# A change to a kernel

A Trainium2 kernel in raw Bass. Each change is traced through the code before it is run; then its result is given, and at the end why.

## The inputs

From the reference program:

~~~python
D_MODEL = 1024
BATCH = 1
SEQ = 1024
DEPTH = 1
N_MIXERS = 3
CHUNK = 64
Q_BLOCK = 128
RMS_EPS = 1e-6
LN_EPS = 1e-5
CONV_WIDTH = D_MODEL
CONV_K = 31
FOX_HEAD_DIM = 64
FOX_HEADS = D_MODEL // FOX_HEAD_DIM
FOX_WIDTH = FOX_HEADS * FOX_HEAD_DIM
SSM_WIDTH = D_MODEL
SSM_GROUP = 16
SSM_GROUPS = SSM_WIDTH // SSM_GROUP
SSM_STATE = 64
DT_MIN = 1e-3
DT_MAX = 1e-1
N_CONV_LAYERS = len(range(0, DEPTH, N_MIXERS))
N_FOX_LAYERS = len(range(1, DEPTH, N_MIXERS))
N_SSM_LAYERS = len(range(2, DEPTH, N_MIXERS))
kernel_name = "interleaved_conv_fox_s5_trunk"
~~~

The reference program's inputs, by name, type and shape:

~~~text
x: float32 [1, 1024, 1024]
norm_g: float32 [1, 1024]
a_w_in: float32 [1, 1024, 3072]
a_conv_w: float32 [1, 31, 1024]
a_conv_b: float32 [1, 1024]
a_ln_g: float32 [1, 1024]
a_ln_b: float32 [1, 1024]
a_w_out: float32 [1, 1024, 1024]
b_w_in: float32 [0, 1024, 4112]
b_f_bias: float32 [0, 16]
b_q_norm: float32 [0, 64]
b_k_norm: float32 [0, 64]
b_w_out: float32 [0, 1024, 1024]
c_w_in: float32 [0, 1024, 2048]
c_log_dt: float32 [0, 64]
c_a_re: float32 [0, 64, 64]
c_a_im: float32 [0, 64, 64]
c_b_re: float32 [0, 64, 64, 16]
c_b_im: float32 [0, 64, 64, 16]
c_c_re: float32 [0, 64, 16, 64]
c_c_im: float32 [0, 64, 16, 64]
c_d: float32 [0, 1024]
c_w_glu: float32 [0, 1024, 1024]
c_b_glu: float32 [0, 1024]
c_w_out: float32 [0, 1024, 1024]
~~~

## The kernel

This version passes the check below. Parts that the changes do not touch are left out, as marked.

~~~python
from contextlib import ExitStack
import concourse.bass as bass
from concourse import mybir
F32 = mybir.dt.float32
F32R = mybir.dt.float32r
U16 = mybir.dt.uint16
ALU = mybir.AluOpType
ACT = mybir.ActivationFunctionType
P = 128
HALF = 512
RMS_EPS = 1e-6
LN_EPS = 1e-5
STAGES = [("ab", 0), ("ab", 1), ("ab", 2), ("ab", 3), ("ab", 4), ("ab", 5), ("ab", 6), ("ab", 7),
          ("g", 0), ("g", 1), ("g", 2), ("g", 3), ("g", 4), ("g", 5), ("g", 6), ("g", 7)]
POOL_TILES = (1, 4)
VECTOR_TILES = (0, 2, 3, 5, 6, 7)
CHAINS = ("odd", "before", "sum")
ROUNDS = [(chain, k) for k in range(1, 16) for chain in CHAINS if (chain, k) != ("before", 15)]
SUM_LAG = 2
LAGGED = [(chain, k - SUM_LAG * (chain == "sum")) for k in range(1, 16 + SUM_LAG) for chain in CHAINS
          if 0 < k - SUM_LAG * (chain == "sum") < 15 + (chain != "before")]
LAGGED.insert(LAGGED.index(("odd", 15)) + 2, ("y_odd", 0))
SHARED_TILE = 7
POOL_TAPS = 11
SHARED = [step for step in LAGGED if step[0] == "odd" or step[0] == "sum" and step[1] < 15]
# ... lines 26 to 36 stand in the diff
POOL_SCALES = {0: (1, 3, 5, 7), 1: (1, 3)}
STEPS_BY = {2: (0, 0, 0), 3: (0, 0, 12), 4: (12, 12, 29), 5: (29, 35, 41),
            6: (41, 41, 59), 7: (59, 65, 71), 8: (71, 71, 87), 9: (87, 94, 100),
            10: (100, 100, 118), 11: (118, 124, 130), 12: (130, 130, 148), 13: (148, 154, 161),
            14: (161, 161, 177), 15: (177, 184, 190), 16: (190, 190, 208), 17: (208, 208, 225),
            18: (225, 225, 243), 19: (243, 243, 262), 20: (262, 262, 272), 21: (272, 272, 272),
            22: (272, 272, 272), 23: (272, 272, 272)}
FIRSTS_BY = {2: (0, 3), 3: (0, 3), 4: (3, 3), 5: (3, 3),
             6: (5, 6), 7: (6, 6), 8: (6, 6), 9: (8, 9),
             10: (9, 9), 11: (9, 9), 12: (11, 12), 13: (12, 12),
             14: (12, 12), 15: (12, 15), 16: (15, 15), 17: (15, 15),
             18: (16, 18), 19: (18, 18), 20: (18, 18), 21: (18, 18),
             22: (18, 18), 23: (18, 18)}
FIRST_AFTER = (0, 0, 0, 14, 14, 16, 35, 36, 38, 52, 53, 55, 74, 75, 77, 93, 94, 94)
# ... lines 51 to 73 left out
W_OP = {op: n + 1 for n, op in enumerate(W_OPS)}
# ... lines 75 to 81 left out
POST = {post: n + 1 for n, post in enumerate(POSTS)}
# ... lines 83 to 90 left out
def gated_conv_layer(nc, x, x_t, w_in, w_out, per_channel, identity, out):
    T, D = x.shape
    NT, KC = T // P, D // P
    HT = (per_channel.shape[1] // KC - 4) // 2
    PAD = HT - 1
    NH = T // HALF
    TPH = HALF // P
    UNITS = [m for kind, j in STAGES for m in ([("b", j), ("a", j)] if kind == "ab" else [("g", j)])]
    NU = len(UNITS)
    PART = {"a": 0, "b": 1, "g": 2}
    Q = HALF // 2
    STEPS = [(j, *step) for j in VECTOR_TILES
             for step in (SHARED if j == SHARED_TILE else [*LAGGED, ("less", 0), ("y_even", 0)])]
    STEP = {step: n + 1 for n, step in enumerate(STEPS)}
    STEP_END = {j: STEP[j, "y_even", 0] for j in VECTOR_TILES}
    FIRSTS = [(j, chain) for j in VECTOR_TILES for chain in CHAINS]
    FIRST = {first: n + 1 for n, first in enumerate(FIRSTS)}
    SUMS = [(j, *step) for j in POOL_TILES for step in [*ROUNDS, ("less", 0), ("y_odd", 0), ("y_even", 0)]]
    SUMS += [(SHARED_TILE, "before", k) for k in range(1, POOL_TAPS)]
    SUM = {step: n + 1 for n, step in enumerate(SUMS)}
    SUM_END = {j: SUM[j, "y_even", 0] for j in POOL_TILES}
    PRODUCTS = [(j, chain, k) for j in POOL_TILES
                for chain, k in [*((chain, 0) for chain in CHAINS), *ROUNDS]]
    PRODUCTS += [(SHARED_TILE, "before", k) for k in range(POOL_TAPS)]
    PRODUCT = {product: n + 1 for n, product in enumerate(PRODUCTS)}
    PRODUCT_END = {j: PRODUCT[j, "sum", HT - 1] for j in POOL_TILES}
    SLOTTED = [product for product in PRODUCTS if product[2] > 0 or product[0] == SHARED_TILE]
    SUM[SHARED_TILE, "before", 0] = SUM[SHARED_TILE, "before", 1]
    ctx = ExitStack()
    with ctx:
        def sb(name, shape, dt=F32, into=ctx):
            return into.enter_context(nc.sbuf_tensor(name, shape, dt))
        def sem(name):
            return ctx.enter_context(nc.semaphore(name))
        nat = sb("nat", [P, NT, D])
        x_hi = sb("x_hi", [P, KC, T], F32R)
        x_lo = sb("x_lo", [P, KC, T], F32R)
        sgate = sb("sgate", [P, KC, T])
        raw = sb("raw", [P, 2, KC * P])
        chan = sb("chan", [P, KC * (2 * HT + 4)])
        ident = sb("ident", [P, P])
        ones = sb("ones", [P, P])
        mean_sq = sb("mean_sq", [P, NT])
        rms = sb("rms", [P, NT])
        half_neg = sb("half_neg", [P, NT])
        stats = sb("stats", [P, NT, KC // 2, 6])
        mean_var = sb("mean_var", [P, NT, 2])
        var_eps = sb("var_eps", [P, NT])
        rstd = sb("rstd", [P, NT])
# ... lines 140 to 144 left out
        sig = sb("sig", [P, 2, HALF])
        first = ExitStack()
        with first:
            w_hi = sb("w_hi", [P, 3, KC, P], F32R, first)
            w_lo = sb("w_lo", [P, 3, KC, P], F32R, first)
            u = sb("u", [P, 4, 3, PAD + HALF], F32, first)
            prod = sb("prod", [P, 4, HALF], F32, first)
            rows = sb("rows", [P, NT, 2 * P], F32, first)
            odd_sum = sb("odd_sum", [P, HALF], F32, first)
            pool_before = sb("pool_before", [P, 1 + HALF], F32, first)
            pconv = sb("pconv", [P, 2, HALF], F32, first)
# ... lines 156 to 158 left out
        for slot in (3, 0, 1, 2):
            if slot == 0:
                spare = sb("spare", [P, 2, KC * P])
            wb[slot] = [sb(f"wb_{part}{slot}", [P, CK, HALF], F32R) for part in ("hi", "lo")]
        raw_late = sb("raw_late", [P, KC * P])
        acc = ctx.enter_context(nc.psum_tensor("acc", [P, 4, HALF], F32))
        mm = ctx.enter_context(nc.psum_tensor("mm", [P, 4, HALF], F32))
# ... lines 166 to 168 left out
        xt_in = [[sem(f"xt_in{h}{k}") for k in range(KC)] for h in range(NH)]
        x_in = [sem(f"x_in{t}") for t in range(NT)]
        raw_in = [sem(f"raw_in{i}") for i in range(2)]
        x_sq_in = [sem(f"x_sq_in{t}") for t in range(NT)]
# ... lines 173 to 195 left out
        whi_ready = sem("whi_ready")
        w3lo_ready = sem("w3lo_ready")
        wlo_ready = sem("wlo_ready")
        unit_ready = {k: sem(f"{k}_ready") for k in "abg"}
        g_read = sem("g_read")
        sig_ready = sem("sig_ready")
        u_ready = sem("u_ready")
        taps_ready = sem("taps_ready")
        both_ready = sem("both_ready")
        firsts_ready = sem("firsts_ready")
        steps_done = sem("steps_done")
        prod_ready = sem("prod_ready")
# ... lines 208 to 215 stand in the diff
        rstd_ready = sem("rstd_ready")
        mean_spread = sem("mean_spread")
        rstd_spread = sem("rstd_spread")
        rstd_copied = sem("rstd_copied")
        y_centred = sem("y_centred")
        z_dve = sem("z_dve")
        z_pool = sem("z_pool")
        actv_ready = sem("actv_ready")
        v_ready = sem("v_ready")
        vhi_ready = sem("vhi_ready")
        vlo_ready = sem("vlo_ready")
        spare_in = [sem(f"spare_in{i}") for i in range(2)]
        wo_in = [[sem(f"wo_in{which}{i}") for i in range(2)] for which in "ab"]
        wb_hi = sem("wb_hi")
        wb_done = sem("wb_done")
        wb_late = sem("wb_late")
        vsum_ready = sem("vsum_ready")
        product_ready = sem("product_ready")
        post_done = sem("post_done")
        y_out = sem("y_out")
        def half_order(m):
            return HALF_ORDER.get(m, (0, 1))
        PASSES = [(0, 1), (1, 1), (0, 0), (1, 0), (2, 0), (3, 0), (2, 1), (3, 1)]
        PASSES += [(m, h) for m in range(4, NU) for h in half_order(m)]
# ... lines 240 to 247 stand in the diff
            TURN[job] = TURN[LATE[n % 2]]
        GATED = [("gated", k, h) for h in range(NH) for k in range(KC)]
        FREE = [bank for bank in range(4) if bank not in (TURN[LATE[0]], TURN[LATE[1]])]
        for n, job in enumerate(GATED):
            TURN[job] = FREE[n % 2]
        BANK, EARLIER, LAST = TURN, {}, {}
# ... lines 254 to 262 stand in the diff
        Z_COUNT.update({kh: n + 1 for n, kh in enumerate(DVE_SCALES)})
        LEFT = [BANK[LATE[2]], BANK[LATE[3]]]
        def y_half(k, h):
            return nat[:, k, :].rearrange("p (s n) -> p s n", s=2)[:, :, Q * h:Q * (h + 1)]
        def by_parity(columns):
            return columns.rearrange("p (s q) -> p s q", s=2)
        def y_part(j, parity):
            return nat[:, j, parity * HALF:(parity + 1) * HALF]
        def norm_spread(h, what):
            return acc[:, 2 * h + what, :]
        def rstd_row(h):
            return rows[:, 2 * h:2 * h + 2, :].rearrange("p t c -> p (t c)")
        def w_raw(which, i):
            if i == 0:
                return raw[:, "ba".index(which), :]
# ... lines 278 to 290 left out
        def product_bank(b, q):
            if b == 6 and q >= TPH - 1:
                return acc[:, q - TPH + 1, 0:HALF // 2]
# ... lines 294 to 300 left out
        def piece_columns(b, q):
            if b == 6 and q >= TPH - 1:
                return slice(HALF // 2 * (q - TPH + 1), HALF // 2 * (q - TPH + 2))
            return slice(0, HALF)
# ... lines 305 to 308 left out
        def out_part(part, t, cols=slice(0, HALF)):
            row, n = TPH * (part[0] == "2") + t, int(part[1]) - 1
            return nat[:, row, n * HALF + cols.start:n * HALF + cols.stop]
        def bank(job):
            return mm[:, BANK[job], :]
        def release(job):
            what, n, h = job
            if what == "unit":
                kind, j = UNITS[n]
                if kind == "b" and (j, h) in RAW_ORDER:
                    return sig_scaled, 3 * RAW_ORDER.index((j, h)) + 1
                if kind == "b":
                    return sig_ready, arrival(j, h) - len(RAW_ORDER)
# ... lines 322 to 329 stand in the diff
                pe.wait_ge(*release(EARLIER[job]))
        def arrival(j, h):
            return NH * j + 1 + half_order(UNITS.index(("a", j))).index(h)
        def col_order(h, k):
            return KC * (1 - h) + k
        def rms_count(t):
            return ROW_ORDER.index(t) + 1 if t >= TPH else TPH + 1 + (t == TPH - 1)
        def rms_spread(h):
            return acc[:, 3 - h, :]
        def first_columns(part):
            return slice(part * KC * P // 2, (part + 1) * KC * P // 2)
        def first_ks(part):
            return slice(part * KC // 2, (part + 1) * KC // 2)
        def nth(kind, m):
            return sum(k == kind for k, _ in UNITS[:m + 1])
        def chain_in(j, chain, k):
            lane, first = {"before": (0, k + 1), "odd": (1, k), "sum": (2, k)}[chain]
            return u[:, j % 4, lane, first:first + HALF]
        def tap(j, chain, k):
            return {"before": w_odd, "odd": w_even, "sum": w_sum}[chain][:, j, k:k + 1]
        def first_k(j, chain):
            return POOL_TAPS if (j, chain) == (SHARED_TILE, "before") else 0
        def bias(j, chain):
            return {"before": 0.0, "odd": conv_b[:, j:j + 1], "sum": bias_twice[:, j:j + 1]}[chain]
        def chain_use(j, chain):
            return 3 * VECTOR_TILES.index(j) + CHAINS.index(chain)
# ... lines 356 to 359 left out
        def pool_sum(chain):
            return pool_before[:, 1:1 + HALF] if chain == "before" else pconv[:, 1 if chain == "odd" else 0, :]
        def terms(hi1, lo1, hi2, lo2):
            return ((hi1, hi2), (hi1, lo2), (lo1, hi2))
        def half(h):
            return slice(h * HALF, (h + 1) * HALF)
        def diag(i):
            return sgate[:, i, 0:P]
        def words(columns):
            return columns.bitcast(U16).rearrange("p (n s) -> p n s", s=2)
        def words_of_rows(side):
            return rows[:, :, side * P:(side + 1) * P].bitcast(U16).rearrange("p t (c s) -> p t c s", s=2)
        def planes():
            return sgate[:, KC - 2, :].bitcast(U16)
        def crossed():
            return sgate[:, KC - 1, :].bitcast(U16).rearrange("p (b c) -> p b c", c=P)
        def wait_lo(engine, h, k):
            engine.wait_ge(xlo_pool, col_order(h, k) + 1)
        block = ctx.enter_context(nc.Block())
        @block.sync
        def _(sp):
            def load_rows(t):
                sp.dma_start(sgate[:, t, :], x[t * P:(t + 1) * P, :]).then_inc(x_sq_in[t], 16)
            def load_columns(h, k):
                sp.dma_start(nat[:, k, half(h)], x_t[h, k]).then_inc(xt_in[h][k], 16)
            def load_weights(m):
                kind, j = UNITS[m]
                sp.dma_start(raw[:, m % 2, :], w_in[PART[kind], j]).then_inc(raw_in[m % 2], 16)
            def cross(j):
# ... lines 389 to 396 stand in the diff
                cols = first_columns(part)
                sp.dma_start(raw[:, m, cols], w_in[PART[kind], j, :, cols]).then_inc(w_first_in[i], 16)
            for k in range(KC):
                for i in PIECES_BEFORE.get(k, ()):
                    load_first_weights(i)
                load_columns(1, k)
            sp.dma_start(ident[:], identity).then_inc(ident_in, 16)
            for k in range(KC):
                for t in ROWS_BEFORE.get(k, ()):
                    load_rows(t)
                load_columns(0, k)
                if k == 5:
                    sp.wait_ge(w_first_lo, 3)
                    load_weights(2)
                    sp.dma_start(chan[:, KC:], per_channel[:, KC:]).then_inc(chan_in, 16)
            for t in range(TPH):
                load_rows(t)
                if t == 2:
                    sp.wait_ge(w_first_lo, 4)
                    load_weights(3)
            for m in range(4, NU):
                if m == 5:
                    sp.wait_ge(w3lo_ready, 1)
                else:
                    sp.wait_ge(wlo_ready, max(m - 4, 1))
                load_weights(m)
                if m in CROSS_AFTER:
                    cross(CROSS_AFTER[m])
            def load_w_out(which, i, n, kp):
                sp.dma_start(w_raw(which, i).rearrange("p (k n) -> p k n", k=2),
                             w_out[n, 2 * kp + i]).then_inc(wo_in["ab".index(which)][i], 16)
            def load_x(h):
                for t in range(TPH * h, TPH * (h + 1)):
                    sp.wait_ge(actv_ready, KC + t + 1)
                    sp.dma_start(nat[:, t, :], x[t * P:(t + 1) * P, :]).then_inc(x_in[t], 16)
            def store(part, t, cols=slice(0, HALF)):
                row, n = TPH * (part[0] == "2") + t, int(part[1]) - 1
                sp.dma_start(out[row * P:(row + 1) * P, n * HALF + cols.start:n * HALF + cols.stop],
# ... lines 435 to 440 stand in the diff
            sp.wait_ge(sums_done, len(SUMS))
            load_w_out("b", 1, 0, 0)
            load_w_out("a", 1, 0, 1)
            for i in range(2):
                sp.wait_ge(wb_done, W_OP["lo", 0, i])
                load_w_out("b", i, 1, 0)
            for i in range(2):
                sp.wait_ge(wb_done, W_OP["lo", 1, i])
                load_w_out("a", i, 1, 1)
            for i in range(2):
                sp.wait_ge(wb_done, W_OP["22-12", 2, i])
                load_w_out("b", i, 0, 0)
            sp.wait_ge(unit_ready["g"], NH * KC)
            for i in range(2):
                sp.dma_start(spare[:, i, :].rearrange("p (k n) -> p k n", k=2), w_out[0, 2 + i]).then_inc(spare_in[i], 16)
            load_x(0)
            load_x(1)
            for i in range(2):
                sp.wait_ge(wb_late, W_BY_VECTOR["+11", 4, i])
                load_w_out("b", i, 1, 0)
            for i in range(2):
                sp.wait_ge(wb_done, W_OP["lo", 4, i])
                load_w_out("a", i, 0, 0)
            for q in range(TPH):
                sp.wait_ge(post_done, POST[0, "11", q])
                store("11", q)
            for i in range(2):
                sp.wait_ge(wb_done, W_OP["12-11", 5, i])
                load_w_out("a", i, 1, 1)
            for q in range(TPH):
                sp.wait_ge(post_done, POST[4, "21", q])
                store("21", q)
            for q in range(TPH):
                sp.wait_ge(post_done, POST[5, "22", q])
                store("22", q)
            for q in range(TPH + 1):
                sp.wait_ge(post_done, POST[6, "12", q])
                store("12", min(q, TPH - 1), piece_columns(6, q))
            sp.wait_ge(y_out, 16 * (NH * NT + 1))
        @block.tensor
        def _(pe):
            def spread_rms(h):
                if h == 1:
# ... lines 484 to 488 left out
                    ins = nc.tensor.matmul(spread, ones_r[:], diags[:, 1, :, :], start=False, stop=True)
                else:
                    for i in range(TPH):
                        pe.wait_ge(diag_ready, i + 1)
                        ins = nc.tensor.matmul(rms_spread(0)[:, i * P:(i + 1) * P], ones[:], diag(i), start=True, stop=True)
                ins.then_inc(rms_all_ready, 1)
            def unit_terms(m, h, k):
                for i, (w, xx) in enumerate(terms(w_hi, w_lo, x_hi, x_lo)):
                    ins = nc.tensor.matmul(bank(("unit", m, h)), w[:, m % 3, k, :], xx[:, k, half(h)],
                                           start=(k == 0 and i == 0), stop=(k == KC - 1 and i == 2))
                if k == KC - 1:
                    ins.then_inc(unit_ready[UNITS[m][0]], 1)
            def raw_term(m, h, k, i):
                piece = FIRST_PIECES.index((m, k // (KC // 2))) + 1
# ... lines 503 to 511 left out
                return nc.tensor.matmul(bank(("unit", m, h)), w[:, m, k, :], xx[:, k, half(h)],
                                        start=(k == 0 and i == 0), stop=(k == KC - 1 and i == 2))
            def project_raw(h):
# ... lines 515 to 517 left out
                for k in range(2 if h == 1 else 0, KC):
                    for m in range(2):
                        for i in range(3):
                            ins = raw_term(m, h, k, i)
                        if k == KC - 1:
                            ins.then_inc(unit_ready[UNITS[m][0]], 1)
                    if (h, k) == SPREAD_AT[1]:
                        spread_rms(1)
            def project(m, h):
                if m == 3:
                    pe.wait_ge(w3lo_ready, 1)
                elif m == 2:
                    pe.wait_ge(w2lo_half_ready, 1)
                else:
                    pe.wait_ge(wlo_ready, m - 2)
                wait_bank(pe, ("unit", m, h))
# ... lines 534 to 542 stand in the diff
                        spread_rms(0)
                    if (m, h, k) in MEAN_SPREAD_AT:
                        spread_mean(MEAN_SPREAD_AT[m, h, k])
# ... lines 546 to 562 stand in the diff
                    ins = nc.tensor.matmul(norm_spread(h, 0)[:, i * P:(i + 1) * P],
                                           mean_var[:, TPH * h + i, 0:1].to_broadcast([P, P]), ident[:],
                                           start=True, stop=True)
                ins.then_inc(mean_spread, 1)
            def spread_rstd(h):
                pe.wait_ge(rstd_ready, h + 1)
                for i in range(TPH):
                    t = TPH * h + i
                    ins = nc.tensor.matmul(norm_spread(h, 1)[:, i * P:(i + 1) * P],
                                           rstd[:, t:t + 1].to_broadcast([P, P]), ident[:], start=True, stop=True)
                ins.then_inc(rstd_spread, 1)
            def product_terms(b, q, k):
                k0, h = V_SLOT[b]
                rows = slice(h * HALF + min(q, TPH - 1) * P, h * HALF + (min(q, TPH - 1) + 1) * P)
                for i, (v, w) in enumerate(terms(x_hi, x_lo, *wb[b % 4])):
                    ins = nc.tensor.matmul(product_bank(b, q), v[:, k0 + k, rows], w[:, k, piece_columns(b, q)],
# ... lines 579 to 581 left out
                if k == CK - 1:
                    ins.then_inc(product_ready, 1)
# ... lines 584 to 589 left out
            def read_norm(h, what):
                if what == 0:
# ... lines 592 to 624 left out
        def _(act):
# ... lines 626 to 630 left out
            def split_raw(h, k):
                act.wait_ge(xt_in[h][k], 16)
                nc.scalar.activation(x_hi[:, k, half(h)], nat[:, k, half(h)], ACT.Copy,
                                     scale=norm_g[:, k:k + 1]).then_inc(xhi_raw, 1)
            def split_first(i):
                m, part = FIRST_PIECES[i]
                act.wait_ge(w_first_in[i], 16)
                nc.scalar.activation(w_hi[:, m, first_ks(part), :].rearrange("p k n -> p (k n)"),
                                     raw[:, m, first_columns(part)], ACT.Copy).then_inc(w_first_hi, 1)
            def rms_diagonal(t):
                act.wait_ge(ident_in, 16)
                act.wait_ge(rms_ready, rms_count(t))
                nc.scalar.activation(diag(t), ident[:], ACT.Copy, scale=rms[:, t:t + 1]).then_inc(diag_ready, 1)
            def copy_rms(h):
                act.wait_ge(rms_all_ready, NH - h)
                nc.scalar.activation(pconv[:, h, :], rms_spread(h), ACT.Copy).then_inc(rms_copied, 1)
            def sigmoid_scaled(j, h):
                done = 3 * RAW_ORDER.index((j, h))
                act.wait_ge(sig_scaled, done + 1)
                nc.scalar.activation(sig[:, h, :], sig[:, h, :], ACT.Sigmoid).then_inc(sig_scaled, 1)
            def split_x(h, k):
                act.wait_ge(hn_ready, col_order(h, k) + 1)
                act.wait_ge(unit_ready["a"], arrival(1 - h, h))
                nc.scalar.activation(x_hi[:, k, half(h)], nat[:, k, half(h)], ACT.Copy).then_inc(xhi_ready, 1)
            def split_w(m):
                act.wait_ge(raw_in[m % 2], 16 * (m // 2))
                if m >= 3:
                    count_used(m - 3)
                nc.scalar.activation(w_hi[:, m % 3, :, :].rearrange("p k n -> p (k n)"), raw[:, m % 2, :],
                                     ACT.Copy).then_inc(whi_ready, 1)
            def count_used(m):
                kind, _ = UNITS[m]
                act.wait_ge(unit_ready[kind], NH * nth(kind, m))
            def read_unit(m, h):
                kind, j = UNITS[m]
                act.wait_ge(unit_ready[kind], arrival(j, h) if kind == "b" else NH * (nth(kind, m) - 1) + h + 1)
                if kind == "b":
                    if j >= 1:
                        act.wait_ge(u_ready, arrival(j - 1, h))
                    nc.scalar.activation(sig[:, h, :], bank(("unit", m, h)), ACT.Sigmoid).then_inc(sig_ready, 1)
                else:
                    nc.scalar.activation(sgate[:, j, h * HALF:(h + 1) * HALF], bank(("unit", m, h)),
                                         ACT.Silu).then_inc(g_read, 1)
            def first_tap(n):
                j, chain = FIRSTS[n]
                act.wait_ge(u_ready, NH * (j + 1))
# ... lines 677 to 679 left out
                if 2 <= use < 4:
                    act.wait_ge(hn_ready, NH * KC)
                elif use >= 4:
                    i, c = divmod(use - 4, len(CHAINS))
                    act.wait_ge(steps_done, last_step_on(VECTOR_TILES[i], CHAINS[c]))
# ... lines 685 to 687 left out
            def product(n):
                j, chain, k = PRODUCTS[n]
                if k == 0:
                    act.wait_ge(u_ready, NH * (j + 1))
                    if chain == "sum":
                        act.wait_ge(both_ready, j + 1)
                    if j == POOL_TILES[-1]:
                        act.wait_ge(sums_done, SUM_END[POOL_TILES[POOL_TILES.index(j) - 1]])
                    dst = pool_sum(chain)
                if k > 0 or j == SHARED_TILE:
                    slot = SLOTTED.index((j, chain, k))
                    if slot >= 4:
                        act.wait_ge(sums_done, SUM[SLOTTED[slot - 4]])
# ... lines 701 to 714 stand in the diff
                elif b in (1, 6):
                    act.wait_ge(wo_in[0][i], 16 if b == 1 else 64)
                elif b == 4:
                    act.wait_ge(wb_late, W_BY_VECTOR["+11", 4, i])
                else:
                    act.wait_ge(wb_done, W_OP[{2: "22-12", 3: "21-", 5: "12-11"}[b], b, i])
                if b == 3:
                    count_used(NU - 1)
                if b > 3:
                    act.wait_ge(product_ready, product_count(b - 4, TPH - 1))
                nc.scalar.activation(w_pair(b, i)[0], w_source(b, i), ACT.Copy).then_inc(wb_hi, 1)
            def split_words(j):
                if j in STEP_END:
                    act.wait_ge(steps_done, STEP_END[j])
                else:
                    act.wait_ge(sums_done, SUM_END[j])
                for i in range(2):
                    nc.scalar.activation(
                        planes()[:, i * T:(i + 1) * T].rearrange("p (h s q) -> p h s q", h=NH, s=2),
                        words(nat[:, j, :])[:, :, i].rearrange("p (s h q) -> p h s q", h=NH, s=2),
                        ACT.Copy).then_inc(planes_ready, 1)
            def join_words(j):
                n = CONV_ORDER.index(j)
                pair, side = divmod(n, 2)
                act.wait_ge(planes_in, 16 * (n + 1))
                if pair:
# ... lines 741 to 747 stand in the diff
            def act_norm(k, h):
                act.wait_ge(z_pool if k in POOL_SCALES[h] else z_dve, Z_COUNT[k, h])
                wait_bank(act, ("gated", k, h))
                nc.scalar.activation(by_parity(bank(("gated", k, h))), y_half(k, h), ACT.Silu, scale=ln_g[:, k:k + 1],
                                     bias=ln_b[:, k:k + 1]).then_inc(actv_ready, 1)
            def split_v(b, k):
                if b in V_SUM:
                    act.wait_ge(vsum_ready, vsum_count(b, k))
                else:
                    k0, h = V_SOURCE[b]
                    act.wait_ge(v_ready, KC * h + k0 + k + 1)
                if b in (2, 3):
                    count_used(NU - 1)
                if b > 3:
                    act.wait_ge(product_ready, product_count(b - 4, TPH - 1))
                nc.scalar.activation(v_pair(b, k)[0], v_raw(b, k), ACT.Copy).then_inc(vhi_ready, 1)
# ... lines 764 to 777 left out
            split_w(2)
# ... lines 779 to 787 left out
            split_w(3)
# ... lines 789 to 796 left out
            sigmoid_scaled(0, 0)
            split_x(1, 6)
            split_x(1, 7)
            sigmoid_scaled(1, 0)
            split_w(4)
            act.wait_ge(chan_in, 16)
            for n in range(2):
                first_tap(n)
            for k in range(KC):
                split_x(0, k)
            read_unit(2, 1)
# ... lines 808 to 814 stand in the diff
                        if begun < FIRSTS_BY[m][i] and (made == PRODUCTS_BY[m][i] or FIRST_AFTER[begun] <= made):
                            first_tap(begun)
                            begun += 1
                        else:
                            product(made)
                            made += 1
                    if (m, h) == (NU - 3, 1):
# ... lines 822 to 838 stand in the diff
                            split_v(0, k)
                        act_norm(6, 0)
                        act_norm(7, 0)
                    if UNITS[m][0] != "a" and m > 2:
                        read_unit(m, h)
                    if m == NU - 3 and h == 1:
                        split_w_out(0, 1)
                        for i in range(2):
                            split_w_out(1, i)
                    if (m, h) in ROWS_AT:
                        join_words(ROWS_AT[m, h])
                    if (m, h) in CROSS_AT:
                        split_words(CROSS_AT[m, h])
            assert made == len(PRODUCTS) and begun == len(FIRSTS)
            for k in range(2):
                act_norm(k, 1)
# ... lines 855 to 858 left out
            for k in range(2, KC):
                act_norm(k, 1)
# ... lines 861 to 876 left out
        def _(dve):
# ... lines 878 to 884 left out
            def rms_diagonal(t):
# ... lines 886 to 888 left out
                nc.vector.tensor_scalar(diags[:, 0, i, :], ident[:], rms[:, t:t + 1], None,
                                        ALU.mult).then_inc(diag_hi_ready, 1)
                dve.wait_ge(diag_hi_ready, i + 1)
                nc.vector.scalar_tensor_tensor(diags[:, 1, i, :], ident[:], rms[:, t:t + 1],
                                               diags[:, 0, i, :].bitcast(F32), ALU.mult,
                                               ALU.subtract).then_inc(diag_lo_ready, 1)
            def make_hn(h, k):
                if k == 0:
                    dve.wait_ge(rms_copied, NH - h)
                dve.wait_ge(xt_in[h][k], 16)
                nc.vector.scalar_tensor_tensor(nat[:, k, half(h)], nat[:, k, half(h)], norm_g[:, k:k + 1],
                                               rms_spread(h), ALU.mult, ALU.mult).then_inc(hn_ready, 1)
            def split_raw(h, k):
                dve.wait_ge(xhi_raw, col_order(h, k) + 1)
                nc.vector.scalar_tensor_tensor(x_lo[:, k, half(h)], nat[:, k, half(h)], norm_g[:, k:k + 1],
# ... lines 904 to 917 left out
            def scale_gate(j, h):
                dve.wait_ge(unit_ready["b"], arrival(j, h))
                dve.wait_ge(rms_copied, NH - h)
                if j:
                    dve.wait_ge(u_ready, arrival(j - 1, h))
                nc.vector.tensor_tensor(sig[:, h, :], bank(("unit", 2 * j, h)), pconv[:, h, :],
                                        ALU.mult).then_inc(sig_scaled, 1)
            def conv_in_raw(j, h):
                dve.wait_ge(sig_scaled, 3 * RAW_ORDER.index((j, h)) + 2)
                nc.vector.tensor_tensor(sig[:, h, :], rms_spread(h), sig[:, h, :], ALU.mult).then_inc(sig_scaled, 1)
                conv_in(2 * j + 1, h)
            def conv_in(m, h):
                _, j = UNITS[m]
                dve.wait_ge(unit_ready["a"], arrival(j, h))
                if (j, h) in RAW_ORDER:
                    dve.wait_ge(sig_scaled, 3 * RAW_ORDER.index((j, h)) + 3)
                else:
                    dve.wait_ge(sig_ready, arrival(j, h) - len(RAW_ORDER))
                if j >= 4:
                    if j - 4 in STEP_END:
                        dve.wait_ge(steps_done, STEP[j - 4, "sum", HT - 1])
                    else:
                        dve.wait_ge(prod_ready, PRODUCT_END[j - 4])
                nc.vector.tensor_tensor(u[:, j % 4, 0:2, PAD + h * Q:PAD + (h + 1) * Q],
                                        bank(("unit", m, h)).rearrange("p (s q) -> p s q", q=Q),
                                        sig[:, h, :].rearrange("p (s q) -> p s q", q=Q), ALU.mult).then_inc(u_ready, 1)
            def step(n):
                j, chain, k = STEPS[n]
                if chain == "less":
                    dve.wait_ge(steps_done, STEP[j, "sum", HT - 1])
                    ins = nc.vector.tensor_tensor(y_part(j, 0), chain_bank(j, "sum"), odd_sum[:], ALU.subtract)
                elif chain == "y_odd":
                    dve.wait_ge(steps_done, STEP[j, "odd", HT - 1])
                    dve.wait_ge(steps_done, STEP[(j, "merge", 0) if j == SHARED_TILE else (j, "before", HT - 2)])
                    if j == VECTOR_TILES[0]:
                        dve.wait_ge(xlo_pool, NH * KC)
                    ins = nc.vector.tensor_tensor(y_part(j, 1), chain_bank(j, "before"), odd_sum[:], ALU.add)
                elif chain == "merge":
                    dve.wait_ge(steps_done, STEP[j, "before", HT - 2])
                    dve.wait_ge(sums_done, SUM[j, "before", POOL_TAPS - 1])
                    ins = nc.vector.tensor_tensor(chain_bank(j, "before"), chain_bank(j, "before"),
                                                  pool_sum("before"), ALU.add)
                elif chain == "y_even":
                    dve.wait_ge(steps_done, STEP[j, "less", 0])
                    ins = nc.vector.tensor_tensor(y_part(j, 0)[:, 1:HALF], y_part(j, 0)[:, 1:HALF],
                                                  chain_bank(j, "before")[:, 0:HALF - 1], ALU.subtract)
                else:
                    if k == first_k(j, chain) + 1:
                        dve.wait_ge(firsts_ready, FIRST[j, chain])
                    else:
                        dve.wait_ge(steps_done, STEP[j, chain, k - 1])
                    dst = chain_bank(j, chain)
                    if (chain, k) == ("odd", HT - 1):
                        dst = odd_sum[:]
                    ins = nc.vector.scalar_tensor_tensor(dst, chain_in(j, chain, k), tap(j, chain, k),
# ... lines 973 to 980 stand in the diff
                dve.wait_ge(stats_ready, NT * (KC // 2 - 1) + TPH * (h + 1))
                for t in range(TPH * h, TPH * (h + 1)):
                    nc.vector.bn_aggr(mean_var[:, t, :],
                                      stats[:, t, :, :].rearrange("p g s -> p (g s)")).then_inc(mv_ready, 1)
            def centre(k, h):
                dve.wait_ge(mean_spread, h + 1)
                nc.vector.tensor_tensor(y_half(k, h), y_half(k, h), by_parity(norm_spread(h, 0)),
                                        ALU.subtract).then_inc(y_centred, 1)
            def add_11(i):
                dve.wait_ge(wo_in[1][i], 48)
                dve.wait_ge(wb_done, W_OP["lo", 2, i])
# ... lines 992 to 996 left out
            def scale(k, h):
# ... lines 998 to 1001 left out
                nc.vector.tensor_tensor(y_half(k, h), y_half(k, h), by_parity(norm_spread(h, 1)),
                                        ALU.mult).then_inc(z_dve, 1)
            def gate(k, h):
                n = KC * h + k
                dve.wait_ge(actv_ready, n + 1)
                dve.wait_ge(g_read, NH * k + h + 1)
                nc.vector.tensor_tensor(sgate[:, k, half(h)], bank(("gated", k, h)), sgate[:, k, half(h)],
# ... lines 1009 to 1081 left out
            for m in range(2, NU):
# ... lines 1083 to 1098 left out
            for h in range(NH):
# ... lines 1100 to 1162 left out
        def _(pool):
# ... lines 1164 to 1171 left out
            def inverse_rms(tiles):
                part = slice(tiles[0], tiles[-1] + 1)
                done = rms_count(tiles[0])
                pool.wait_ge(sumsq_ready, ROW_ORDER.index(tiles[-1]) + 1)
# ... lines 1176 to 1180 left out
            def finish_x_lo(h, k):
                pool.wait_ge(xhi_ready, col_order(h, k) + 1)
                nc.gpsimd.tensor_tensor(x_lo[:, k, half(h)], nat[:, k, half(h)], x_hi[:, k, half(h)].bitcast(F32),
                                        ALU.subtract).then_inc(xlo_pool, 1)
            def finish_w_lo(m):
                pool.wait_ge(whi_ready, m - 1)
                if m == 2:
                    nc.gpsimd.tensor_tensor(w_lo[:, 2, 0:KC // 2, :].rearrange("p k n -> p (k n)"), raw[:, 0, 0:HALF],
# ... lines 1189 to 1194 left out
            def scale(k, h):
                pool.wait_ge(rstd_copied, h + 1)
                pool.wait_ge(y_centred, KC * h + k + 1)
                nc.gpsimd.tensor_tensor(y_half(k, h), y_half(k, h), by_parity(rstd_row(h)), ALU.mult).then_inc(z_pool, 1)
            def w_out_op(what, b, i):
                source = w_source(b, i)
                if what == "lo":
                    pool.wait_ge(wb_hi, 2 * b + i + 1)
                    hi, lo = w_pair(b, i)
                    ins = nc.gpsimd.tensor_tensor(lo, source, hi.bitcast(F32), ALU.subtract)
                elif what == "22-12":
                    pool.wait_ge(wo_in[0][i], 32)
                    pool.wait_ge(wo_in[1][i], 32)
                    ins = nc.gpsimd.tensor_tensor(source, source, w_raw("b", i), ALU.subtract)
                elif what == "21-":
                    pool.wait_ge(spare_in[i], 16)
                    pool.wait_ge(wb_late, W_BY_VECTOR["+11", 4, i])
                    ins = nc.gpsimd.tensor_tensor(source, source, w_raw("a", i), ALU.subtract)
                else:
                    pool.wait_ge(wo_in[1][i], 64)
                    pool.wait_ge(wo_in[0][i], 48)
                    ins = nc.gpsimd.tensor_tensor(source, source, w_raw("a", i), ALU.subtract)
                ins.then_inc(wb_done, 1)
            def add_lanes(j):
                pool.wait_ge(u_ready, NH * (j + 1))
                nc.gpsimd.tensor_tensor(u[:, j % 4, 2, PAD:], u[:, j % 4, 0, PAD:], u[:, j % 4, 1, PAD:],
                                        ALU.add).then_inc(both_ready, 1)
            def add_up(n):
                j, chain, k = SUMS[n]
                if chain == "less":
                    pool.wait_ge(sums_done, SUM[j, "sum", HT - 1])
                    ins = nc.gpsimd.tensor_tensor(pconv[:, 0, :], pconv[:, 0, :], pconv[:, 1, :], ALU.subtract)
                elif chain == "y_odd":
                    pool.wait_ge(sums_done, SUM[j, "less", 0])
                    ins = nc.gpsimd.tensor_tensor(y_part(j, 1), pconv[:, 1, :], pool_before[:, 1:1 + HALF], ALU.add)
                elif chain == "y_even":
                    ins = nc.gpsimd.tensor_tensor(y_part(j, 0), pconv[:, 0, :], pool_before[:, 0:HALF], ALU.subtract)
                else:
                    pool.wait_ge(prod_ready, PRODUCT[j, chain, k])
                    if k > 1:
                        pool.wait_ge(sums_done, SUM[j, chain, k - 1])
                    summand = pool_sum(chain)
                    if (j, k) == (SHARED_TILE, 1):
                        pool.wait_ge(sums_done, SUM_END[POOL_TILES[-1]])
                        summand = prod[:, SLOTTED.index((j, chain, 0)) % 4, :]
                    ins = nc.gpsimd.tensor_tensor(pool_sum(chain), summand,
                                                  prod[:, SLOTTED.index((j, chain, k)) % 4, :], ALU.add)
                ins.then_inc(sums_done, 1)
            pool.wait_ge(exponent_ready, 1)
            for t in range(TPH, NT):
                inverse_rms((t,))
            pool.wait_ge(xlo_raw, NH * KC)
# ... lines 1247 to 1258 left out
            for n in range(len(SUMS) + 1):
                while due < NU and n >= W_LO_AT[due] or summed < KC and (n, due) >= BOTH_AT[summed]:
# ... lines 1261 to 1269 left out
            assert (due, summed) == (NU, KC)
            w_out_op(*W_OPS[0])
            for h in range(NH):
# ... lines 1273 to 1286 left out
def kernel(**inputs):
# ... lines 1288 to 1293 left out
    T, D = x.shape
    KC = D // P
    x = x.reshape(T // HALF, HALF // 2, 2, D).transpose(0, 2, 1, 3).reshape(T, D)
    x_t = x.T.reshape(KC, P, T // HALF, HALF).transpose(2, 0, 1, 3)
# ... lines 1298 to 1300 left out
    w_out = w_out.reshape(KC // 2, 2, P, D // HALF, HALF).transpose(3, 0, 2, 1, 4)
    def by_channel(v):
        return v.reshape(KC, P).T
# ... lines 1304 to 1313 left out
    aps = [nc.dram_tensor(k, v.shape, F32, kind="ExternalInput").ap() for k, v in arrays.items()]
    out = nc.dram_tensor("y", [T, D], F32, kind="ExternalOutput").ap()
    gated_conv_layer(nc, *aps, out)
    r = run_bass_kernel_spmd(nc, [arrays], core_ids=[0])
    y = r.results[0]["y"].reshape(T // HALF, 2, HALF // 2, D).transpose(0, 2, 1, 3)
    return y.reshape(1, T, D)
~~~

## The check

Each version is built for the chip and then run in the instruction-level simulator with its race detector on. The run must end, and the outputs must be finite and agree with the reference within bounds. A version can fail by a data race, a semaphore race, a deadlock, NaN or inf, wrong values, a read of memory that it has not written, or a refusal by the build. The simulator fills memory that was never written with NaN and refuses most reads of bytes that still belong to an earlier tile.

## Change 1, to the kernel above

~~~diff
--- before.py
+++ after.py
@@ -26,11 +26,10 @@
 for n in range(14 - POOL_TAPS):
     SHARED.insert(len(SHARED) - 2 + n, ("before", POOL_TAPS + 1 + n))
 SHARED += [("merge", 0), ("sum", 15), ("y_odd", 0), ("less", 0), ("y_even", 0)]
-LAST_TRANSPOSES = (21, 1, 1)
 CROSSED = (0, 2, 1, 3, 5, 6, 4)
-CROSS_AT = {(6, 1): 0, (9, 1): 2, (11, 1): 1, (13, 0): 3, (16, 0): 5, (18, 1): 6, (20, 0): 4}
-ROWS_AT = {(7, 0): 0, (10, 0): 2, (12, 0): 1, (13, 1): 3, (16, 1): 5, (19, 0): 6, (20, 1): 4}
-CROSS_AFTER = {10: 0, 13: 2, 15: 1, 16: 3, 19: 5, 22: 6, 23: 4}
+CROSS_AT = {(6, 1): 0, (9, 1): 2, (11, 1): 1, (13, 0): 3, (16, 0): 5, (18, 0): 6, (19, 0): 4}
+ROWS_AT = {(7, 0): 0, (10, 0): 2, (12, 0): 1, (13, 1): 3, (16, 1): 5, (18, 1): 6, (20, 0): 4}
+CROSS_AFTER = {10: 0, 13: 2, 15: 1, 16: 3, 19: 5, 21: 6, 23: 4}
 STATS_AT = {10: [0], 14: [1], 19: [2]}
 MEAN_SPREAD_AT = {(22, 0, 0): 0, (22, 0, 4): 1}
 RSTD_SPREAD_AT = {(22, 0, 4): 0, (22, 0, 7): 1}
@@ -208,8 +207,7 @@
         sums_done = sem("sums_done")
         planes_ready = sem("planes_ready")
         planes_in = sem("planes_in")
-        ct_ready = sem("ct_ready")
-        ct_copied = sem("ct_copied")
+        rows_joined = sem("rows_joined")
         stats_ready = sem("stats_ready")
         mv_ready = sem("mv_ready")
         veps_ready = sem("veps_ready")
@@ -240,8 +238,6 @@
         JOBS = []
         for m, h in PASSES:
             JOBS += [("unit", m, h)]
-            if (m, h) == LAST_TRANSPOSES[:2]:
-                JOBS += [("conv", SHARED_TILE, of) for of in range(NH)]
         TURN = {job: n % 4 for n, job in enumerate(JOBS)}
         LATE = [("unit", m, h) for m, h in PASSES if m >= NU - 2]
         for n, job in enumerate(LATE):
@@ -254,9 +250,9 @@
         for job in JOBS + GATED:
             EARLIER[job] = LAST.get(BANK[job])
             LAST[BANK[job]] = job
-        CONV_JOBS = [(j, h) for kind, j, h in JOBS if kind == "conv"]
-        CONV_ORDER = [*CROSSED, *(j for j, h in CONV_JOBS if h == 0)]
-        CT = {(j, h): NH * n + h + 1 for n, j in enumerate(CONV_ORDER) for h in range(NH)}
+        CONV_ORDER = [*CROSSED, SHARED_TILE]
+        ROWS_OF = {(j, h): NH * n + NH for n, j in enumerate(CROSSED) for h in range(NH)}
+        ROWS_OF.update({(SHARED_TILE, h): NH * len(CROSSED) + 2 * (h + 1) for h in range(NH)})
         DVE_SCALES = [(k, h) for h in range(NH) for k in range(KC) if k not in POOL_SCALES[h]]
         Z_COUNT = {(k, h): sum(len(POOL_SCALES[i]) for i in range(h)) + POOL_SCALES[h].index(k) + 1
                    for h in range(NH) for k in POOL_SCALES[h]}
@@ -322,8 +318,6 @@
                 if kind == "a":
                     return u_ready, arrival(j, h)
                 return g_read, NH * j + h + 1
-            if what == "conv":
-                return ct_copied, CT[n, h]
             return v_ready, KC * h + n + 1
         def wait_bank(pe, job):
             if EARLIER[job]:
@@ -389,8 +383,12 @@
                 n = CONV_ORDER.index(j)
                 sp.wait_ge(planes_ready, 2 * (n + 1))
                 if n > 0:
-                    sp.wait_ge(ct_copied, NH * n)
+                    sp.wait_ge(rows_joined, NH * n)
                 sp.dma_start_transpose(crossed(), planes()).then_inc(planes_in, 16)
+            def cross_half(h):
+                sp.wait_ge(planes_ready, 2 * (len(CROSSED) + h + 1))
+                sp.wait_ge(rows_joined, NH * len(CROSSED))
+                sp.dma_start_transpose(crossed()[:, NT * h:NT * (h + 1), :], planes()[:, T * h:T * (h + 1)]).then_inc(planes_in, 16)
             def load_first_weights(i):
                 m, part = FIRST_PIECES[i]
                 kind, j = UNITS[m]
@@ -435,6 +433,8 @@
                              out_part(part, t, cols)).then_inc(y_out, 16)
             sp.wait_ge(wlo_ready, NU - 4)
             load_w_out("b", 0, 0, 0)
+            for h in range(NH):
+                cross_half(h)
             sp.wait_ge(wlo_ready, NU - 3)
             load_w_out("a", 0, 0, 1)
             sp.wait_ge(steps_done, len(STEPS))
@@ -534,9 +534,6 @@
                 for k in range(KC):
                     if (m, k) == (2, KC // 2):
                         pe.wait_ge(wlo_ready, 1)
-                    if (m, h, k) == LAST_TRANSPOSES:
-                        for of in range(NH):
-                            transpose_conv(SHARED_TILE, of)
                     if (m, h) in ((2, 1), (4, 0)):
                         wait_lo(pe, h, k)
                     if (m, h, k) == SPREAD_AT[0]:
@@ -546,17 +543,6 @@
                     if (m, h, k) in RSTD_SPREAD_AT:
                         spread_rstd(RSTD_SPREAD_AT[m, h, k])
                     unit_terms(m, h, k)
-            def transpose_conv(j, h):
-                wait_bank(pe, ("conv", j, h))
-                if j in STEP_END:
-                    pe.wait_ge(steps_done, STEP_END[j])
-                else:
-                    pe.wait_ge(sums_done, SUM_END[j])
-                for i in range(TPH):
-                    start = Q * h + P * (i % 2)
-                    ins = nc.tensor.transpose(bank(("conv", j, h))[:, i * P:(i + 1) * P],
-                                              y_part(j, i // 2)[:, start:start + P], ident[:])
-                ins.then_inc(ct_ready, 1)
             def spread_mean(h):
                 pe.wait_ge(mv_ready, TPH * (h + 1))
                 for i in range(TPH):
@@ -701,14 +687,6 @@
                     dst = prod[:, slot % 4, :]
                 nc.scalar.activation(dst, chain_in(j, chain, k), ACT.Identity, scale=tap(j, chain, k),
                                      bias=bias(j, chain) if k == 0 else 0.0).then_inc(prod_ready, 1)
-            def copy_conv(j, h):
-                act.wait_ge(ct_ready, CT[j, h] - NH * len(CROSSED))
-                pair, side = divmod(CONV_ORDER.index(j), 2)
-                if pair:
-                    act.wait_ge(stats_ready, NT * pair)
-                nc.scalar.activation(rows[:, TPH * h:TPH * (h + 1), side * P:(side + 1) * P],
-                                     bank(("conv", j, h)).rearrange("p (t c) -> p t c", c=P),
-                                     ACT.Copy).then_inc(ct_copied, 1)
             def split_w_out(b, i):
                 if b == 0:
                     act.wait_ge(wo_in[1][i], 16)
@@ -741,7 +719,21 @@
                     act.wait_ge(stats_ready, NT * pair)
                 for i in range(2):
                     nc.scalar.activation(words_of_rows(side)[:, :, :, i], crossed()[:, NT * i:NT * (i + 1), :],
-                                         ACT.Copy).then_inc(ct_copied, 1)
+                                         ACT.Copy).then_inc(rows_joined, 1)
+            def split_half(h):
+                act.wait_ge(steps_done, STEP_END[SHARED_TILE])
+                for i in range(2):
+                    start = T * h + HALF * i
+                    nc.scalar.activation(by_parity(planes()[:, start:start + HALF]),
+                                         by_parity(words(nat[:, SHARED_TILE, :])[:, :, i])[:, :, Q * h:Q * (h + 1)],
+                                         ACT.Copy).then_inc(planes_ready, 1)
+            def join_half(h):
+                act.wait_ge(planes_in, 16 * (len(CROSSED) + h + 1))
+                act.wait_ge(stats_ready, NT * (KC // 2 - 1))
+                for i in range(2):
+                    start = NT * h + TPH * i
+                    nc.scalar.activation(words_of_rows(1)[:, TPH * h:TPH * (h + 1), :, i],
+                                         crossed()[:, start:start + TPH, :], ACT.Copy).then_inc(rows_joined, 1)
             def copy_rstd(h):
                 act.wait_ge(rstd_spread, h + 1)
                 nc.scalar.activation(rstd_row(h), norm_spread(h, 1), ACT.Copy).then_inc(rstd_copied, 1)
@@ -808,7 +800,11 @@
             act.wait_ge(taps_ready, 2)
             made, begun = 0, 2
             for m in range(2, NU):
-                if 2 < m < NU - 2:
+                if 2 < m < NU - 3:
+                    split_w(m + 2)
+                if m == NU - 3:
+                    for h in range(NH):
+                        split_half(h)
                     split_w(m + 2)
                 for i, h in enumerate(half_order(m)):
                     while made < PRODUCTS_BY[m][i] or begun < FIRSTS_BY[m][i]:
@@ -822,17 +818,17 @@
                         act.wait_ge(steps_done, len(STEPS))
                         act.wait_ge(sums_done, len(SUMS))
                         split_w_out(0, 0)
-                    if (m, h) == LAST_TRANSPOSES[:2]:
+                    if (m, h) == (NU - 3, 1):
                         for of in range(NH):
-                            copy_conv(SHARED_TILE, of)
+                            join_half(of)
                     if (m, h) == (NU - 2, 0):
                         copy_rstd(0)
                     if (m, h) == (NU - 2, 1):
                         copy_rstd(1)
-                        act_norm(0, 0)
-                        act_norm(1, 0)
+                        for k in range(4):
+                            act_norm(k, 0)
                     if (m, h) == (NU - 1, 0):
-                        for k in range(2, 6):
+                        for k in range(4, 6):
                             act_norm(k, 0)
                     if (m, h) == (NU - 1, 1):
                         for k in range(CK):
@@ -973,8 +969,7 @@
                                                          chain_bank(j, chain), ALU.mult, ALU.add)
                 ins.then_inc(steps_done, 1)
             def take_stats(g, tiles=range(NT)):
-                dve.wait_ge(ct_copied, max(CT[j, 1 if j in CROSSED else tiles[-1] // TPH]
-                                           for j in CONV_ORDER[2 * g:2 * g + 2]))
+                dve.wait_ge(rows_joined, max(ROWS_OF[j, tiles[-1] // TPH] for j in CONV_ORDER[2 * g:2 * g + 2]))
                 for t in tiles:
                     nc.vector.bn_stats(stats[:, t, g, :], rows[:, t, :]).then_inc(stats_ready, 1)
             def moments(h):
~~~

### Trace

1. Hunks, in order.
 - Tables: LAST_TRANSPOSES goes. CROSS_AT, ROWS_AT and CROSS_AFTER move tiles 6 and 4 earlier.
 - Semaphores: ct_ready and ct_copied go; rows_joined arrives.
 - JOBS: the two conv jobs of tile 7 go, so `mm` banks shift.
 - CT becomes ROWS_OF. The conv branch of `release` goes.
 - SP: `cross` waits on rows_joined. `cross_half` is new (planes_ready, rows_joined, planes_in, sgate rows 6 and 7), called twice after a w_out load.
 - PE: `transpose_conv` and its call go.
 - ACT: `copy_conv` goes. `split_half` and `join_half` are new. split_half runs before split_w(23), and act_norm(2,0) and (3,0) move to (22,1).
 - DVE: `take_stats` waits on rows_joined.

2. Counts. CROSSED has 7 tiles, so `join_words` gives rows_joined 14. join_half(0) makes 16 and join_half(1) makes 18. ROWS_OF: tile 0 is 2, tile 6 (n=5) is 12, tile 4 (n=6) is 14, and (7,0), (7,1) are 16 and 18. take_stats(3) uses CONV_ORDER[6:8] = (4,7): max(14,16)=16 for tiles 0..3 and 18 for tiles 4..7. rows_joined is raised by ACT alone, in queue order, so these thresholds name the right joins.

3. Layout. `planes()` is sgate row 6 as U16, [128, 2048]. split_half(0) fills 0:512 (low words) and 512:1024 (high words); split_half(1) fills 1024:1536 and 1536:2048. The source is `words(...)[:, :, i]`, 1024 values seen as 2 by 512 and cut to columns Q*h..Q*h+256, which is 2 by 256 and matches the destination. The transpose of half h moves [128,1024] into 8 blocks from 8h. join_half reads blocks 8h+4i..8h+4i+3 into rows 4h..4h+3, side 1. Tile 7 is CONV_ORDER index 7, so side 1 is right. The values agree. 2-byte words, 128 partitions and an SBUF destination suit the DMA transpose, and SP issues it through HWDGE.

4. Are sgate rows 6 and 7 free? `read_unit` writes them for units 22 and 23. split_half runs at the start of m=21 and join_half at (21,1), both earlier on ACT. The DMA read of planes finishes before planes_in is full, and join_half(1) waits for 16*9=144. split_half(0) overwrites planes only after join_words(4), at (20,0), waited for 112. Both transposes come from SP, hence one stream, so the Trainium skill's crossbar corruption between two streams does not arise here.

5. Bank schedule. JOBS is now 48 units. The late ones are (22,0)=44 on bank 0 and (22,1)=45 on bank 1; LATE[n % 2] puts (23,h) there too. FREE is therefore [2,3], last used by (21,0)=42 and (21,1)=43. Gated 0 waits for g_read 11 and gated 1 for g_read 12, both given by ACT before it reaches (22,1). Gated 2 waits for v_ready 1, a DVE gate whose place in the DVE list is left out. No printed line shows a circle.

6. Does the earlier tile 6 crossing block? `split_words(6)` at (18,0) waits for steps_done 235 (5 tiles of 47). STEPS_BY[18] = (225,225,243), so DVE reaches 235 in its third share. The tile 6 firsts are numbers 13..15, and FIRSTS_BY[17] ends at 15, so they were issued earlier. cross(6) follows load_weights(21), which waits for wlo_ready 17. The join at (18,1) is later than the crossing because g units run halves in order 0,1: `NH * (nth(kind, m) - 1) + h + 1` counts them so. The pool's W_LO_AT, which times the low weights, is left out.

7. Tile 4: split at (19,0) waits for SUM_END[4]=94, join at (20,0), cross after load 23. Products for it come from ACT beforehand, by a left-out PRODUCTS_BY. FIRST_AFTER's final 94 points to that count being reached around m=18, but this is not proof.

8. Does split_half before split_w(23) make a circle? It waits for all 272 steps. `merge` waits for SUM[7,"before",10], which is sum 104, the last. If the pool met `finish_w_lo(23)` before sum 104, it would wait for whi_ready 22, which ACT raises only after split_half. W_LO_AT[23] decides and is left out. The loop `for n in range(len(SUMS) + 1)` permits the value 104, where no circle exists. A deadlock is possible but not shown. On SP, cross_half needs only wlo_ready 20 first, from split_w(22) at m=20.

9. How does planes_in count the two halves? For the seven full tiles, `cross` waits for rows_joined NH*n before the next transpose. That count follows join_words(n-1), which itself waited for 16*n. Only one transpose was ever in flight, so each threshold belonged to one DMA.

10. cross_half has no such link. cross_half(0) waits for planes_ready 16 and rows_joined 14; cross_half(1) waits for planes_ready 18 and the same rows_joined 14. Neither waits on planes_in, nor on rows_joined 16. On ACT, split_half(1) directly follows split_half(0), while join_half(0) is far off at (21,1). So SP issues both transposes without any wait for the first to complete, and both do `.then_inc(planes_in, 16)`.

11. Does the queue order them? The two start from 112. join_half(0) waits for 128. The Trainium skill's DMA page says a count shared by two DMAs in flight can be met by early increments of the later one, and that completion is not FIFO per issuing engine. For example, twelve increments of transpose 0 and four of transpose 1 give 128 while blocks 0..7 are still partly unwritten. The wait can therefore be met by different increments. join_half(0) may then read old crossed bytes, the leftovers of tile 4, and the read is unordered with the DMA write.

12. Could another wait close it? join_half(0) also waits for stats_ready 24, which comes from tiles 5 and 6 and says nothing of these DMAs. join_half(1), at 144, needs all of both and is sound. Elsewhere in the printed code, loads that overlap in flight and are waited on singly have a semaphore each: `xt_in[h][k]`, `x_in[t]`, `raw_in[m % 2]`, `wo_in[which][i]`. `y_out` is waited on only for its total. planes_in is the first to be shared with an intermediate threshold.

13. Weighing. Layout, counts and banks hold. The circle in step 8 depends on an unseen table. The shared planes_in count is present on every schedule, since nothing orders the two transposes and join_half(0) waits on an intermediate value. The forecast is a semaphore race on planes_in at the wait for 128, with the unordered read of crossed behind it.

Verdict before the run: it fails with a semaphore race (chance of passing: 17 in 100).

### Result

The version failed with a semaphore race.

~~~text
SemaphoreRace: Activation (I-2662) waits for semaphore $179 planes_in >= 128, which can be met by SP (I-150) (incremented it to 128) and also by SP (I-153) (incremented it to 144): on hardware the wait may pass after either.
~~~

## Trying a fix

Steps 10 and 11 found it: I-2662 is `join_half(0)` waiting for `planes_in` >= 128; I-150 and I-153 are the transposes from `cross_half(0)` and `cross_half(1)`, in flight together. The second needs its own semaphore; both can then still overlap.

~~~diff
--- before.py
+++ after.py
@@ -208,4 +208,5 @@
         planes_ready = sem("planes_ready")
         planes_in = sem("planes_in")
+        second_half_in = sem("second_half_in")
         rows_joined = sem("rows_joined")
         stats_ready = sem("stats_ready")
@@ -389,5 +390,6 @@
                 sp.wait_ge(planes_ready, 2 * (len(CROSSED) + h + 1))
                 sp.wait_ge(rows_joined, NH * len(CROSSED))
-                sp.dma_start_transpose(crossed()[:, NT * h:NT * (h + 1), :], planes()[:, T * h:T * (h + 1)]).then_inc(planes_in, 16)
+                done = second_half_in if h else planes_in
+                sp.dma_start_transpose(crossed()[:, NT * h:NT * (h + 1), :], planes()[:, T * h:T * (h + 1)]).then_inc(done, 16)
             def load_first_weights(i):
                 m, part = FIRST_PIECES[i]
@@ -729,5 +731,8 @@
                                          ACT.Copy).then_inc(planes_ready, 1)
             def join_half(h):
-                act.wait_ge(planes_in, 16 * (len(CROSSED) + h + 1))
+                if h:
+                    act.wait_ge(second_half_in, 16)
+                else:
+                    act.wait_ge(planes_in, 16 * (len(CROSSED) + 1))
                 act.wait_ge(stats_ready, NT * (KC // 2 - 1))
                 for i in range(2):
~~~

Only the first half now raises `planes_in` from 112 to 128, and `second_half_in` counts only the second to 16, so neither wait can be met by the other transpose. The halves touch disjoint columns of `planes()` and blocks of `crossed()`. The semaphore total equals that before the change: two were removed and two stand in their place. What remains is a hidden fault, such as the circle of step 8, which rests on the left-out `W_LO_AT`. Chance of passing: 85 in 100.

The patched version passed the check.

The passing run bears out that neither wait of `join_half` can be met by the other half's transpose, and that the possible circle of step 8 did not close; the patched version was not run on a chip. The patch cures the fault, and it adds no wait between the transposes, so `cross_half(1)` may still be issued while the first is in flight. It gives up no part of the change.

## Why change 1 failed

A wait for part of a semaphore's total shows which DMAs have landed only if every increment that it does not count is ordered after the wait, or after the increments that it counts. The message reports a breach of this rule, and the Trainium skill's DMA page reports stale reads seen on trn2 when two DMAs in flight shared one semaphore. Before the change, `cross` waited for `ct_copied` NH*n, which came only after the previous `join_words` had waited for its own transpose.

On a chip, a join could therefore read blocks that had not landed; this kernel was not run on one.

The trace in hindsight. Steps 9 to 11 decided it and hold, and step 12's remark that the wait for 144 is sound holds as well.

The failing run already showed that `split_half` had run, since both transposes had been issued. The passing run of the patched version keeps that order and ends, so the circle of step 8 and the open deadlock questions of steps 5 to 7 did not come true. Those steps rest in part on left-out lines: the DVE order, `W_LO_AT` and `PRODUCTS_BY`. Step 7's reading of `FIRST_AFTER` was marked as no proof. Step 12's survey covers printed loads only. Step 1 is inexact on one table: `CROSS_AFTER` moves tile 6 alone, and tile 4 stays after load 23, as step 7 has it.

To carry over. When several DMAs share a semaphore, check for each intermediate threshold whether the later DMA is ordered after that wait, or after the increments that the wait counts. If neither holds, the count does not say which has landed: give each DMA its own semaphore, order them, or wait for the total.
